# A change to a kernel

A Trainium2 kernel in raw Bass. Each change is traced through the code before it is run; then its result is given, and at the end why.

## The inputs

From the reference program:

~~~python
D_MODEL = 1024
BATCH = 1
SEQ = 512
DEPTH = 2
HEAD_DIM = 64
ROPE_THETA = 10000.0
NORM_EPS = 1e-6
Q_BLOCK = 128
NEG_INF = -1e30
FORCE_SELECT = 1e9
NSA_HEADS = 8
NSA_KV_GROUPS = 2
NSA_HEADS_PER_GROUP = NSA_HEADS // NSA_KV_GROUPS
NSA_CMP_LEN = 32
NSA_CMP_STRIDE = 16
NSA_SEL_LEN = 64
NSA_SEL_TOPK = 16
NSA_WINDOW = 512
NSA_BRANCHES = 3
MOBA_HEADS = 8
MOBA_BLOCK = 256
MOBA_TOPK = 3
MEM_LEN = 256
MEM_HEADS = 4
RET_HEADS = 4
RET_QK_DIM = D_MODEL // RET_HEADS
RET_V_DIM = 2 * D_MODEL // RET_HEADS
RET_CHUNK = 128
NSA_Q_W = NSA_HEADS * HEAD_DIM
NSA_KV_W = NSA_KV_GROUPS * HEAD_DIM
MOBA_W = MOBA_HEADS * HEAD_DIM
MEM_W = MEM_HEADS * HEAD_DIM
RET_QK_W = RET_HEADS * RET_QK_DIM
RET_V_W = RET_HEADS * RET_V_DIM
EVEN_SPLITS = (NSA_Q_W, NSA_KV_W, NSA_KV_W, NSA_KV_W, NSA_KV_W, NSA_KV_W, NSA_KV_W,
               NSA_BRANCHES * NSA_HEADS, NSA_Q_W,
               MOBA_W, MOBA_W, MOBA_W, MOBA_W,
               MEM_W, MEM_W)
DEPTH_2 = 1
ATT_HEADS = 8
def setup_inputs(seed=0):
    out = dict(first_inputs(seed))
    for name, value in second_inputs(seed + 1).items():
        if name != "x":
            out[name + "_2"] = value
    return out
def setup_inputs(seed=0):
    import zlib
    import numpy as np
    out = dict(_drawn_inputs(seed))
    spreads = {}
    factors = {'l0_norm_g': 6.254,
     'l0_nsa_gate_b': 6.514,
     'l0_cmp_pe_k': 8.0,
     'l0_cmp_pe_v': 9.9,
     'mem_norm_g': 8.0,
     'attn_sink_2': 64.0,
     'norm_ple_2': 2.945,
     'l1_norm_g': 8.0}
    for name, (base, spread) in spreads.items():
        noise = np.random.default_rng([zlib.crc32(name.encode()), seed]).standard_normal(out[name].shape)
        drawn = base * np.exp(spread * noise) if base else spread * noise
        out[name] = jnp.asarray(drawn.astype(out[name].dtype))
    for name, factor in factors.items():
        out[name] = (out[name] * factor).astype(out[name].dtype)
    return out
~~~

## The kernel

This version passes the check below. Parts that the changes do not touch are left out, as marked.

~~~python
from contextlib import ExitStack
import numpy as np
import concourse.bass as bass
from concourse import mybir
F32 = mybir.dt.float32
I32 = mybir.dt.int32
ALU = mybir.AluOpType
ACT = mybir.ActivationFunctionType
AX = mybir.AxisListType
P = 128
T = 512
TT = T // P
D = 1024
KD = D // P
# ... lines 15 to 25 left out
CONST = {}
VEC = {}
# ... lines 28 to 89 left out
def build(nc, a, out):
    es = ExitStack()
    with es:
# ... lines 93 to 106 left out
        hT = sb("hT", [P, KD, T])
        pos = sb("pos", [P, 2, T], I32)
        tabs = sb("tabs", [P, 2, T])
        cos, sin = tabs[:, 0, :], tabs[:, 1, :]
        arena = nc.sbuf_base
        fence = sb("arena", [P, NT, T])
        def at(name, tile, shape, dt=F32, skip=0):
            uses[name] = uses.get(name, 0) + 1
            name = name if uses[name] == 1 else f"{name}_{uses[name]}"
            return nc.alloc_sbuf_tensor_at(name, shape, dt, offset=arena + 4 * T * tile + skip)
        ring.extend(at(f"ring{i}", 8 * (i - RING), [P, SLOT]) for i in range(RING, 5))
        ring.append(hT[:, :, :].rearrange("p k n -> p (k n)"))
        def tiles(name, where):
            return [at(f"{name}{i}", t, [P, T])[:, :] for i, t in enumerate(where)]
        def con(name, i=None, n=None):
            at_, width = CONST[name]
            if i is not None:
                at_, width = at_ + i * n, n
            return cst[:, at_:at_ + width]
        def par(name, i=None):
            at_, width = VEC[name]
            return vec[:, at_:at_ + width] if i is None else vec[:, at_ + i:at_ + i + 1]
        ident = con("ident")
        ones = con("ones")
        stored = sem("stored")
        w_loaded = [sem(f"w_loaded{i}") for i in range(WIDE)]
        tiles_done = sem("tiles_done")
        act_evac = sem("act_evac")
        dve_evac = sem("dve_evac")
        act_self = sem("act_self")
        dve_self = sem("dve_self")
        pool_self = sem("pool_self")
        pe_self = sem("pe_self")
        squared, raw_ready, summed = sem("squared"), sem("raw_ready"), sem("summed")
        var_ready, root_ready = sem("var_ready"), sem("root_ready")
        turns_ready, tables_done = sem("turns_ready"), sem("tables_done")
        counts = {"tiles": 0, "act": 0, "dve": 0, "squared": 0, "raw": 0, "norms": 0, "summed": 0, "tables": 0}
        class Own:
            def __init__(self, s):
                self.s, self.n = s, 0
            def __call__(self, ins):
                self.n += 1
                ins.then_inc(self.s, 1)
                return self.n
            def wait(self, eng, n=None):
                if (n or self.n) > 0:
                    eng.wait_ge(self.s, n or self.n)
        actq, dveq, poolq, peq = Own(act_self), Own(dve_self), Own(pool_self), Own(pe_self)
        stream = []
        last_tile = {}
        issued = [0]
        def add_block(w, rows, c0, n):
            kt = rows // P
            assert kt * n <= SLOT
            stream.append((w[:, c0:c0 + n].rearrange("(k p) n -> p k n", p=P), kt, n))
            return len(stream) - 1
        def slot(j):
            e = j - EXP[0][0]
            if e < 0:
                return j % RING
            return (2, 3, 4, EXP[0][0] % RING, (EXP[0][0] + 1) % RING, 5)[e % WIDE]
        def block_ap(j):
            _, kt, n = stream[j]
            return ring[slot(j)][:, 0:kt * n].rearrange("p (k n) -> p k n", k=kt)
        EVEN = {}
        w = a["l0_w_in"]
        for name, c0, n in [("kv1", 512, 512), ("kv2", 1024, 280), ("nq", 0, 512), ("nz", 1304, 512),
                            ("mq", 1816, 512), ("mk", 2328, 512), ("mv", 2840, 512), ("mz", 3352, 512),
                            ("e", 3864, 512)]:
            EVEN[name] = add_block(w, D, c0, n)
        MK0 = add_block(a["l0_w_mem_kv"], D, 0, 512)
        MK1 = add_block(a["l1_w_mem_kv"], D, 0, 512)
        w = a["l0_w_out"]
        WO0 = []
        for c in range(4):
            WO0.append(len(stream))
            stream.append((w[:, c * 256:(c + 1) * 256], 10, 256))
        ODD = [add_block(a["l1_w_in"], D, c * 512, 512) for c in range(13)]
# ... lines 185 to 195 stand in the diff
        WO2 = [add_block(a["w_out_2"][0], D, c * 512, 512) for c in range(2)]
        EXP = []
        for p in range(NE // 2):
            blocks = []
            for w in ("w_exp_gate_2", "w_exp_up_2", "w_exp_down_2"):
                for half in range(2):
                    for e in range(2):
                        blocks.append(add_block(a[w][0, 2 * p + e, half * 512:(half + 1) * 512, :], 512, 0, D))
            EXP.append(blocks)
        WPL = add_block(a["w_ple_2"][0], 256, 0, 1024)
        WPG = [add_block(a["w_ple_gate_2"][0], D, c * 512, 512) for c in range(2)]
        def load_special(sp, j):
# ... lines 208 to 213 stand in the diff
                        sp.dma_start(dst[:, k, :].rearrange("p (i g d) -> p g i d", g=2, i=4)[:, g],
                                     view[:, k, :].rearrange("p (g i d) -> p g i d", g=2, i=4)[:, g]).then_inc(s, 16)
                return
            pairs = view[0:512, :].rearrange("(g i d) n -> g d i n", g=2, i=4)
            for g in range(2):
                sp.dma_start(dst[g * 64:(g + 1) * 64, 0:4, :], pairs[g]).then_inc(s, 16)
# ... lines 220 to 226 stand in the diff
            level[slot(j)] += 16 * (1 if j not in special else 3 if j in WO0 else 16 if j in paired else 2)
            loads_of[j] = level[slot(j)]
        def issue_blocks(sp, upto):
            while issued[0] < min(upto, len(stream)):
                j = issued[0]
                e = j - EXP[0][0]
                last = j - RING if e < 0 else j - WIDE if e >= WIDE else j - 5 if e in (3, 4) else -1
                if last >= 0:
                    sp.wait_ge(tiles_done, last_tile[last])
                if j in special:
                    load_special(sp, j)
                else:
                    sp.dma_start(block_ap(j), stream[j][0]).then_inc(w_loaded[slot(j)], 16)
                issued[0] += 1
        def wait_block(pe, j):
            pe.wait_ge(w_loaded[slot(j)], loads_of[j])
        class Jobs:
            def __init__(self, jobs, banks):
                self.jobs, self.banks, self.t0 = jobs, banks, counts["tiles"]
                self.order = sorted(range(len(jobs)), key=lambda n: (jobs[n].get("late", n), "late" in jobs[n], n))
                self.done_at, self.waited, self.mine = {}, set(), None
                for n in self.order:
                    counts[jobs[n]["eng"]] += 1
                    self.done_at[n] = (act_evac if jobs[n]["eng"] == "act" else dve_evac, counts[jobs[n]["eng"]])
                counts["tiles"] += len(jobs)
                for n, job in enumerate(jobs):
                    if job.get("block") is not None:
                        last_tile[job["block"]] = self.t0 + n + 1
                self.used = [j["block"] for j in jobs if j.get("block") is not None]
            def issue(self, sp, upto=None):
                if self.used and max(self.used) < EXP[0][0]:
                    issue_blocks(sp, upto or min(max(self.used) + RING + 1, EXP[0][0]))
            def out(self, n):
                return self.jobs[n]["out"](bank[self.banks[n % len(self.banks)]])
            def product(self, pe, n, lo=0, hi=99):
                job, nb = self.jobs[n], len(self.banks)
                if lo == 0:
                    if job.get("block") is not None and job["block"] not in self.waited:
                        self.waited.add(job["block"])
                        wait_block(pe, job["block"])
                    if n >= nb:
                        pe.wait_ge(*self.done_at[n - nb])
                    if job.get("after") is not None:
                        pe.wait_ge(*self.done_at[job["after"]])
                    for need in job.get("needs", ()):
                        pe.wait_ge(*need)
                if "columns" in job:
                    mm = job["columns"](pe, self.out(n))
                    hi = lo
                else:
                    mats = job["mats"]
                    hi = min(hi, len(mats))
                    for i in range(lo, hi):
                        if "ready" in job:
                            pe.wait_ge(*job["ready"][i])
                        if "mats_after" in job:
                            pe.wait_ge(*self.done_at[job["mats_after"][i]])
                        mm = pe.matmul(self.out(n), *mats[i], start=i == 0, stop=i == len(mats) - 1)
                    if hi < len(mats):
                        return
                mm.then_inc(tiles_done, 1)
            def take(self, eng, kind, n):
                job = self.jobs[n]
                if job["eng"] == kind:
                    if self.mine is not None and kind == "dve":
                        eng.wait_ge(*self.mine)
                    if kind == "dve":
                        self.mine = self.done_at[n]
                    eng.wait_ge(tiles_done, self.t0 + n + 1)
                    for m in job.get("with", ()):
                        eng.wait_ge(*self.done_at[m])
                    job["evac"](eng, self.out(n), actq if kind == "act" else dveq).then_inc(self.done_at[n][0], 1)
                if kind + "_then" in job:
                    job[kind + "_then"](eng, self.done_at[n])
        def run_products(jobs, begin=None, upto=None, end_sync=None):
            dense = Jobs(jobs, range(6))
            begin = begin or {}
            with nc.Block() as block:
                @block.sync
                def _(sp):
                    if "sync" in begin:
                        begin["sync"](sp)
                    dense.issue(sp, upto)
                    if end_sync is not None:
                        end_sync(sp)
                @block.tensor
                def _(pe):
                    for n in range(len(jobs)):
                        dense.product(pe, n)
                @block.scalar
                def _(act):
                    if "act" in begin:
                        begin["act"](act)
                    for n in dense.order:
                        dense.take(act, "act", n)
                @block.vector
                def _(dve):
                    if "dve" in begin:
                        begin["dve"](dve)
                    for n in dense.order:
                        dense.take(dve, "dve", n)
        def whole(b):
            return b[:, :]
        def to(dst, func=None, scale=1.0):
            def evac(eng, ps, own):
                if own is actq:
                    return eng.activation(dst, ps, func or ACT.Copy, scale=scale)
                if not isinstance(scale, float) or scale != 1.0:
                    return eng.tensor_scalar(dst, ps, scale, None, ALU.mult)
                return eng.tensor_copy(dst, ps)
            return evac
        def times(dst, factor, scale=None):
            def evac(dve, ps, own):
                if scale is None:
                    return dve.tensor_tensor(dst, ps, factor, ALU.mult)
                return dve.scalar_tensor_tensor(dst, ps, scale, factor, ALU.mult, ALU.mult)
            return evac
        def then_act(dst, func):
            def hook(act, done):
                act.wait_ge(*done)
                act.activation(dst, dst, func)
            return hook
        def fm_mats(j, c, src, n=P, kt=KD):
            wb = block_ap(j)
            return [(wb[:, k, c:c + n], src[:, k, :]) for k in range(kt)]
# ... lines 352 to 354 left out
        class Factor:
# ... lines 356 to 363 left out
            def columns_job(self, diag, needs):
# ... lines 365 to 394 left out
                return dict(columns=columns, out=lambda b: b[:, 0:len(self.accs) * nt], eng="dve", evac=evac, act_then=root,
                            needs=needs)
            def row_job(self, diag, i, after, more=None):
# ... lines 398 to 404 left out
                return dict(mats=[(ones, diag[i])], out=lambda b: b[:, 0:n], eng="dve", evac=evac, after=after)
        def squares_of(x, gains, h, gain, sq, accs):
# ... lines 407 to 437 left out
            return dict(act=on_act, add=add, act_then=act_then, dve_then=dve_then,
                        ready=[(raw_ready, r0 + k + 1) for k in range(KD)],
                        summed=(summed, counts["summed"]))
        def turns_of(position, inv, ang, u, kk):
# ... lines 442 to 446 left out
            def on_dve(dve):
# ... lines 448 to 452 left out
                for i, (dst, turn) in enumerate(((cos, 0.25), (sin, 0.0))):
# ... lines 454 to 462 left out
                    dve.tensor_scalar(dst, u, -3.1415925, None, ALU.max).then_inc(turns_ready, 1)
            def on_act(act):
                for i, dst in enumerate((cos, sin)):
                    act.wait_ge(turns_ready, 2 * n - 1 + i)
                    act.activation(dst, dst, ACT.Sin).then_inc(tables_done, 1)
            return dict(dve=on_dve, act=on_act, done=(tables_done, 2 * n))
# ... lines 469 to 577 left out
        NQ, NKC, NVC, NKS, NKW, NZ, MQ, MK, MZ, EQ, EZ = 0, 4, 5, 6, 7, 8, 12, 16, 20, 24, 26
# ... lines 579 to 594 left out
        raw = squares_of(xT, [lambda m: 1.0], hT, lambda m: par("g_l0", m), [xsq], xfac.accs)
# ... lines 596 to 600 left out
        def load_x(sp):
            for c in range(4):
                sp.dma_start(xT[:, 2 * c:2 * c + 2, :], a["xT"][2 * c * P:(2 * c + 2) * P, :]
# ... lines 604 to 635 left out
        jobs = []
        def fm(j, c, tile, scale=1.0):
            jobs.append(dict(block=j, mats=fm_mats(j, c, hT), out=whole, eng="act", evac=to(proj[:, tile, :], None, scale)))
            return len(jobs) - 1
        def fm_row(j, c, tile, func=None, scale=None):
            dst = proj[:, tile, :]
            jobs.append(dict(block=j, mats=fm_mats(j, c, hT), out=whole, eng="dve", evac=times(dst, row, scale)))
            if func is not None:
                jobs[-1]["act_then"] = then_act(dst, func)
        def rotary(tile, src):
# ... lines 646 to 651 left out
            jobs.append(dict(block=None, mats=[(con("rot"), x)], out=whole, eng="dve", evac=evac, after=src))
        def tm(j, c, n, dst, t):
            jobs.append(dict(block=j, mats=tm_mats(j, c, n, hT, t), out=lambda b: b[:, 0:n], eng="act",
                             evac=to(dst, None, xfac.col(t)), **{"with": [cols]}))
# ... lines 656 to 670 left out
        jobs.append(xfac.row_job(xdiag, 0, cols, more=(cos, sin)))
# ... lines 672 to 681 left out
        for t in range(TT):
            jobs.append(dict(block=j, mats=tm_mats(j, 256, 24, hT, t), out=lambda b: b[:, 0:24], eng="dve",
# ... lines 684 to 687 left out
        for i in range(4):
            dst = proj[:, NZ + i, :]
            jobs.append(dict(block=EVEN["nz"], mats=fm_mats(EVEN["nz"], i * P, hT), out=whole, eng="dve",
                             evac=times(dst, row), act_then=then_act(dst, ACT.Silu)))
# ... lines 692 to 714 left out
        for l, j in enumerate((MK0, MK1)):
            for i in range(2):
                jobs.append(dict(block=j, mats=[(block_ap(j)[:, k, i * P:(i + 1) * P], memh[:, k, :]) for k in range(KD)],
                                 out=lambda b: b[:, 0:MEM], eng="dve", evac=times(memk[l][:, i, :], mfac.rows[0])))
            for t in range(2):
                jobs.append(dict(block=j, mats=[(memh[:, k, t * P:(t + 1) * P], block_ap(j)[:, k, 256:512])
# ... lines 721 to 723 left out
        run_products(jobs, begin=dict(sync=load_x, act=begin_act, dve=begin_dve))
# ... lines 725 to 856 left out
        def set_evac(dst, n):
            def evac(dve, ps, r):
                return dve.tensor_tensor(dst, ps[:, 0:n * HD].rearrange("p (h d) -> p h d", d=HD),
# ... lines 860 to 862 left out
        for branch, kt_, v in ((1, NKS, nvs), (2, NKW, nvw)):
            for t in range(TT):
                groups.append(dict(units=units_of(t, [head(NQ + h % 4, h // 4) for h in range(8)],
# ... lines 866 to 869 left out
        for t in range(TT):
            groups.append(dict(units=units_of(t, [head(MQ + h // 2, h % 2) for h in range(8)],
# ... lines 872 to 875 left out
        for t in range(TT):
            groups.append(dict(units=[(head(EQ + h // 2, h % 2)[:, t * P:(t + 1) * P],
# ... lines 878 to 920 left out
        raw = squares_of(xT, [lambda m: 1.0], hT, lambda m: par("g_l1", m), [tiles("l1_sq", range(54, 62))], fac1.accs)
# ... lines 922 to 926 left out
        jobs = []
        for c, j in enumerate(WO0):
            for m in (2 * c, 2 * c + 1):
                jobs.append(dict(block=j, mats=[(block_ap(j)[:, k, (m % 2) * P:(m % 2 + 1) * P], y0[k]) for k in range(10)],
                                 out=whole, eng="dve", evac=add_to(m), act_then=raw["act_then"](m),
                                 dve_then=raw["dve_then"](m)))
        def fm1(j, c, evac, eng, **more):
            jobs.append(dict(block=j, mats=fm_mats(j, c, hT), out=whole, eng=eng, evac=evac, **more))
# ... lines 935 to 957 left out
        for c in range(4):
            for t in range(TT):
                j = ODD[4 + c]
                jobs.append(dict(block=j, mats=tm_mats(j, 0, 512, hT, t), out=whole, eng="act",
                                 evac=to(rv[:, t, c * 512:(c + 1) * 512], None, fac1.col(t)), **{"with": [cols1]}))
        row1 = fac1.rows[0]
        for i in range(16):
            fm1(ODD[8 + i // 4], (i % 4) * P, times(rz[i], row1), "dve", act_then=then_act(rz[i], ACT.Silu))
        for i in range(2):
            fm1(ODD[12], i * P, times(eq[i], row1, 0.125), "dve")
        for i in range(2):
            fm1(ODD[12], 256 + i * P, times(ez[i], row1), "dve", act_then=then_act(ez[i], ACT.Silu))
        run_products(jobs, begin=dict(act=turns["act"], dve=turns["dve"]))
        memo = at("mem_out1", 32, [P, TT, 4, HD])
        groups = [dict(units=[(eq[h // 2][(h % 2) * 64:(h % 2) * 64 + 64, t * P:(t + 1) * P],
# ... lines 973 to 997 left out
        sT = hT[:, 0:4, :]
        ro = hT[:, 4:8, :]
# ... lines 1000 to 1062 left out
                    dve.wait_ge(act_self, a1 + 9)
                    dveq(dve.reciprocal(st, st))
                last_steps(RH - 1)
            @block.scalar
            def _(act):
                for h in range(RH):
                    d1, p1 = first_of[h], p0 + 13 * h
                    if h + 1 < RH:
                        act.wait_ge(dve_self, d1 + TT)
                        act.dma_start(decay[:, :], a["decay"][:, (h + 1) * T:(h + 2) * T])\
                           .then_inc(decay_loaded, 16)
                    for m in range(4):
                        if h > 0:
                            act.wait_ge(dve_self, d1 + TT + 4 + m + 1)
                        act.wait_ge(pe_self, p1 + 4 + m + 1)
                        actq(act.activation(ro[:, m, :], bank[4 + m][:, :], ACT.Copy))
                    for m in range(4):
                        act.wait_ge(dve_self, mean_of[h] + 1 + m)
                        if m >= 2:
                            act.wait_ge(pe_self, p1 + 10 + m - 2)
                        actq(act.activation(rq2[:, m % 2, :], ro[:, m, :], ACT.Square))
                    act.wait_ge(dve_self, mean_of[h] + 5)
                    actq(act.activation(st, st, ACT.Sqrt))
        y1 = rz + ez
        aq = at("aq", 0, [P, 4, T])
        AQ = [aq[:, i, :] for i in range(4)]
        AK, = tiles("ak", (4,))
        av = at("av", 5, [P, TT, P])
        z = at("z", 6, [16, 2, T])
        GQ, GK = tiles("gq", range(12, 16)), tiles("gk", range(16, 20))
        gv = [at(f"gv{t}", w, [P, D]) for t, w in enumerate((8, 10, 20, 22))]
        GR = tiles("gr", range(46, 54))
        GA = tiles("ga", range(38, 46))
        GG = tiles("gg", [24, 25, 26, 27, 54, 55, 56, 57])
        tmp = at("rot_tmp2", 58, [P, 2, T])
        fac2 = Factor("l2", tiles("l2_acc", (33, 34)), tiles("l2_row", (37, 32)))
        diag2 = tiles("l2_diag", (35, 36))
        r1_row, r2_row = fac2.rows
        raw = squares_of(xT, [lambda m: 1.0, lambda m: par("g_fin", m)], hT, lambda m: gfm[:, m:m + 1],
                         [tiles("l2_sq", range(12, 20)), tiles("l2_sqg", range(46, 54))], fac2.accs)
        turns = turns_of(pos[:, 1, :], con("inv2"), *tiles("turn_l2", range(3)))
        res = xT
        def restore(m):
            def hook(dve, done):
                dve.wait_ge(*raw["ready"][m])
                dveq(dve.scalar_tensor_tensor(res[:, m, :], res[:, m, :], par("g_fin", m), r1_row, ALU.mult, ALU.mult))
            return hook
        jobs = []
        for m, j in enumerate(WO1):
            jobs.append(dict(block=j, mats=[(block_ap(j)[:, k, :], y1[k]) for k in range(18)], out=whole, eng="dve",
                             evac=add_to(m), act_then=raw["act_then"](m), dve_then=raw["dve_then"](m)))
        def fm2(name, c, evac, eng, func=None, dst=None):
            j = W2[name]
            jobs.append(dict(block=j, mats=fm_mats(j, c, hT), out=whole, eng=eng, evac=evac))
            if func is not None:
                jobs[-1]["act_then"] = then_act(dst, func)
            return len(jobs) - 1
        def rotary2(x, src):
            def evac(dve, ps, own):
                own(dve.tensor_tensor(tmp[:, 0, :], ps, sin, ALU.mult))
                own(dve.tensor_tensor(tmp[:, 1, :], x, cos, ALU.mult))
                own.wait(dve)
                return dve.tensor_tensor(x, tmp[:, 0, :], tmp[:, 1, :], ALU.add)
            jobs.append(dict(block=None, mats=[(con("rot2"), x)], out=whole, eng="dve", evac=evac, after=src))
        def query2(i):
            jobs.append(dict(block=W2["aq"], mats=fm_mats(W2["aq"], i * P, hT), out=whole, eng="act",
                             evac=to(AQ[i], None, 0.125)))
            return len(jobs) - 1
        c = [query2(0)]
        jobs[-1]["ready"] = raw["ready"]
        cols2 = len(jobs)
        jobs.append(fac2.columns_job(diag2, [raw["summed"]]))
        jobs[cols2]["dve_then"] = lambda dve, done: dve.wait_ge(tables_done, 6)
        c.append(query2(1))
        jobs.append(fac2.row_job(diag2, 1, cols2, more=(cos, sin)))
        jobs.append(fac2.row_job(diag2, 0, cols2))
        c += [query2(2), query2(3)]
        c.append(fm2("akv", 0, to(AK), "act"))
# ... lines 1141 to 1146 stand in the diff
        run_products(jobs, begin=dict(act=turns["act"], dve=turns["dve"]))
# ... lines 1148 to 1157 stand in the diff
            fm2("gk", i * P, times(GK[i], r2_row), "dve")
        for i in range(8):
            jobs[-8 + i]["dve_then"] = restore(i)
        for c in range(2):
            for t in range(TT):
                j = W2[f"gv{c}"]
                jobs.append(dict(block=j, mats=tm_mats(j, 0, 512, hT, t), out=whole, eng="act",
                                 evac=to(gv[t][:, c * 512:(c + 1) * 512], None, fac2.col(t, 1))))
# ... lines 1166 to 1172 stand in the diff
        bst = sb("band_stats", [P, 2, 4, 2])
        b_score, b_peak, b_exp, b_scaled = sem("b_score"), sem("b_peak"), sem("b_exp"), sem("b_scaled")
        b_turn, b_turned, b_value, b_out = sem("b_turn"), sem("b_turned"), sem("b_value"), sem("b_out")
        def reach(t):
            return max(t - 1, 0), min(t + 2, TT)
        def of_pair(x, i):
            return x.rearrange("p (g i) -> p i g", g=2)[:, i]
        with nc.Block() as block:
            @block.sync
            def _(sp):
                for i, name in enumerate(("fwd", "bwd")):
                    sp.dma_start(up[:, i, :], a[f"gla_gate_up_{name}_2"][0]).then_inc(up_loaded, 16)
                dense.issue(sp)
# ... lines 1186 to 1193 stand in the diff
                            pe.wait_ge(b_exp, s)
                        for g in range(2):
                            r = slice(g * 64, (g + 1) * 64)
                            mm = pe.matmul(psum[:, 2 + g, 0:(hi - lo) * P], AQ[i][r, t * P:(t + 1) * P],
                                           AK[r, lo * P:hi * P], start=True, stop=True)
                        mm.then_inc(b_score, 1)
                    if 1 <= s <= NU:
                        n = s - 1
                        lo, hi = reach(units[n][0])
                        pe.wait_ge(b_scaled, n + 1)
                        if n > 0:
                            pe.wait_ge(b_turned, n)
                        for g in range(2):
                            for b in range(hi - lo):
                                mm = pe.transpose(psum[:, 4 + g, b * P:(b + 1) * P], band_p[n % 2][:, g, b * P:(b + 1) * P],
                                                  ident)
                        mm.then_inc(b_turn, 1)
                    if s >= 2:
                        n = s - 2
                        t, i = units[n]
                        lo, hi = reach(t)
                        pe.wait_ge(b_turned, n + 1)
                        if i == 0 and t >= 2:
                            pe.wait_ge(b_out, t - 1)
                        for b in range(hi - lo):
                            for g in range(2):
                                mm = pe.matmul(bank[6 + t % 2][g * 64:(g + 1) * 64, i * P:(i + 1) * P],
                                               av[:, lo + b, g * 64:(g + 1) * 64], band_pt[n % 2][:, g, b * P:(b + 1) * P],
                                               start=b == 0, stop=b == hi - lo - 1)
                        mm.then_inc(b_value, 1)
            @block.vector
# ... lines 1225 to 1231 stand in the diff
                    lo, hi = reach(t)
                    w = (hi - lo) * P
                    nm, tot, es, rv_ = (bst[:, s % 2, x, :] for x in range(4))
                    dve.wait_ge(b_score, s + 1)
                    if t > 0:
                        dveq(dve.tensor_tensor(psum[:, 2:4, 0:P], psum[:, 2:4, 0:P],
                                               con("behind").unsqueeze(1).to_broadcast([P, 2, P]), ALU.add))
                    if t < TT - 1:
                        dveq(dve.tensor_tensor(psum[:, 2:4, w - P:w], psum[:, 2:4, w - P:w],
                                               con("causal").unsqueeze(1).to_broadcast([P, 2, P]), ALU.add))
                    dveq.wait(dve)
                    dveq(dve.tensor_reduce(nm, psum[:, 2:4, 0:w], AX.X, ALU.max, negate=True))
                    dveq.wait(dve)
                    dve.tensor_tensor(nm, nm, of_pair(nsink, i), ALU.min).then_inc(b_peak, 1)
                    dve.wait_ge(b_exp, s + 1)
                    dveq(dve.tensor_tensor(tot, tot, es, ALU.add))
                    dveq.wait(dve)
                    dveq(dve.reciprocal(rv_, tot))
                    dveq.wait(dve)
                    p = band_p[s % 2][:, :, 0:w]
                    dve.tensor_tensor(p, p, rv_.unsqueeze(2).to_broadcast([P, 2, w]), ALU.mult).then_inc(b_scaled, 1)
# ... lines 1253 to 1259 stand in the diff
                        w = (hi - lo) * P
                        act.wait_ge(b_turn, n + 1)
                        if n >= 2:
                            act.wait_ge(b_value, n - 1)
                        act.activation(band_pt[n % 2][:, :, 0:w], psum[:, 4:6, 0:w], ACT.Copy).then_inc(b_turned, 1)
                    if s < NU:
                        t, i = units[s]
                        lo, hi = reach(t)
                        w = (hi - lo) * P
                        nm, tot, es = (bst[:, s % 2, x, :] for x in range(3))
                        act.wait_ge(b_peak, s + 1)
                        if s >= 2:
                            act.wait_ge(b_turn, s - 1)
                        for g in range(2):
                            act.activation(band_p[s % 2][:, g, 0:w], psum[:, 2 + g, 0:w], ACT.Exp, bias=nm[:, g:g + 1],
                                           accum_out=tot[:, g:g + 1])
                        for g in range(2):
                            ins = act.activation(es[:, g:g + 1], par("sink", 4 * g + i), ACT.Exp, bias=nm[:, g:g + 1])
                        ins.then_inc(b_exp, 1)
                    if s >= 2 and units[s - 2][1] == 3:
                        t = units[s - 2][0]
                        act.wait_ge(b_value, s - 1)
                        act.activation(aq[:, :, t * P:(t + 1) * P], bank[6 + t % 2].rearrange("p (i q) -> p i q", i=4),
                                       ACT.Copy).then_inc(b_out, 1)
        jobs = []
        for i in range(8):
            fm2(f"gr{i // 4}", (i % 4) * P, times(GR[i], r2_row), "dve")
        for i in range(8):
            fm2(f"ga{i // 4}", (i % 4) * P, times(GA[i], r2_row), "dve")
        for i in range(8):
            fm2(f"gg{i // 4}", (i % 4) * P, times(GG[i], r2_row), "dve")
        dense = Jobs(jobs, (0, 1))
        la, t1, t2, cum = tiles("gla_scan", range(33, 37))
        sets = [tiles("gla_set", (28, 29, 37)), [pos[:, 0, :].bitcast(F32), pos[:, 1, :].bitcast(F32), *tiles("gla_ke", (62,))]]
        decs = [sb(f"gla_dec{i}", [P, 8]) for i in range(2)]
        am = at("gla_am", 5, [P, TT, P])
        ket = at("gla_ket", 4, [P, TT, P])
        st_ = at("gla_state", 58, [P, 8, 256])
        hsq = [tabs[:, v, :] for v in range(2)]
        X, A, K, O = bank[2], bank[3], bank[4:6], bank[6:8]
        turns = [(h, d) for h in range(4) for d in range(2)]
        NT_ = len(turns)
        zs, z_abs, z_min, lns, sums, decayed, mixed = (sem("zs"), sem("z_abs"), sem("z_min"), sem("lns"), sem("sums"),
                                                       sem("decayed"), sem("mixed"))
        attn_done, am_done, ket_t, ket_out, kv_done, chain = (sem("attn_done"), sem("am_done"), sem("ket_t"),
                                                              sem("ket_out"), sem("kv_done"), sem("chain"))
        inter_done, o_copied, hn_sum, hn_root, hn_out, silued = (sem("inter_done"), sem("o_copied"), sem("hn_sum"),
                                                                 sem("hn_root"), sem("hn_out"), sem("silued"))
        hn_ln, sigmoided = sem("hn_ln"), sem("sigmoided")
        cum3 = cum.rearrange("p (c l) -> p c l", l=64)
        g3 = cum3[:, :, 63:64].to_broadcast([P, 8, 64])
        def c3(x):
            return x.rearrange("p (c l) -> p c l", l=64)
        def bias(n):
            h, d = turns[n]
            return par("bias_f" if d == 0 else "bias_b", h)
        def chunks(n):
            return list(range(8)) if turns[n][1] == 0 else list(range(7, -1, -1))
        def kv_at(i):
            return K[i % 2][:, i // 2 % 2 * 256:i // 2 % 2 * 256 + 256]
        with nc.Block() as block:
            @block.sync
            def _(sp):
                dense.issue(sp)
            @block.tensor
            def _(pe):
                def half(x):
                    if x < 2 * len(jobs):
                        dense.product(pe, x // 2, x % 2 * 4, x % 2 * 4 + 4)
                def gate(n):
                    h, d = turns[n]
                    if n >= 2:
                        pe.wait_ge(ket_out, n - 1)
                    elif n == 1:
                        pe.wait_ge(z_min, 1)
                    pe.matmul(X[:, :], up[:, d, h * P:(h + 1) * P], z[:, d, :], start=True, stop=True).then_inc(zs, 1)
                def head_sums(h):
                    pe.wait_ge(o_copied, 2 * h + 2)
# ... lines 1338 to 1410 left out
            def _(act):
# ... lines 1412 to 1441 left out
                for n, (h, d) in enumerate(turns):
# ... lines 1443 to 1452 left out
                    if n == 3:
                        for i in range(8):
                            act.wait_ge(*dense.done_at[i])
# ... lines 1456 to 1459 left out
            def _(dve):
# ... lines 1461 to 1513 left out
                dense.take(dve, "dve", 0)
                for n, (h, d) in enumerate(turns):
# ... lines 1516 to 1522 left out
                    dense.take(dve, "dve", j)
# ... lines 1524 to 1529 left out
                    dense.take(dve, "dve", j + 1)
# ... lines 1531 to 1534 left out
                    if j + 2 < len(jobs):
                        dense.take(dve, "dve", j + 2)
# ... lines 1537 to 1543 left out
        raw = squares_of(res, [lambda m: 1.0], hT, lambda m: par("g_ffn", m),
                         [tiles("ffn_sq", [28, 29, 30, 31, 56, 57, 58, 59])], ffn.accs)
        router_loaded, ple_loaded = sem("router_loaded"), sem("ple_loaded")
        jobs = []
# ... lines 1548 to 1560 left out
        for m in range(8):
            jobs.append(dict(block=WBA, mats=[(block_ap(WBA)[:, k, m * P:(m + 1) * P], AQ[k]) for k in range(4)],
                             out=whole, eng="dve", evac=times_gate(GA[m], m + 1)))
        for m in range(8):
            j = WBG[m // 4]
            jobs.append(dict(block=j, mats=[(block_ap(j)[:, k, (m % 4) * P:(m % 4 + 1) * P], GR[k]) for k in range(8)],
                             out=whole, eng="dve", evac=times_gate(GG[m], 9 + m, GA[m])))
        for m in range(8):
            j = WO2[m // 4]
            jobs.append(dict(block=j, mats=[(block_ap(j)[:, k, (m % 4) * P:(m % 4 + 1) * P], GA[k]) for k in range(8)],
# ... lines 1571 to 1578 left out
        run_products(jobs, begin=dict(act=small_loads), upto=EXP[0][0] + 3)
# ... lines 1580 to 1617 left out
        with nc.Block() as block:
            @block.sync
            def _(sp):
                issue_blocks(sp, EXP[0][5])
                sp.wait_ge(rows_t, 8)
                issue_blocks(sp, EXP[-1][-1] + WIDE + 1)
            @block.tensor
            def _(pe):
# ... lines 1626 to 1647 left out
                for t in range(TT):
                    for k in range(KD):
                        mm = pe.matmul(bank[0][:, t * NE:(t + 1) * NE], hT[:, k, t * P:(t + 1) * P], wr[:, k, :],
                                       start=k == 0, stop=k == KD - 1)
                mm.then_inc(logit_t, 1)
                for n in range(8):
                    if n >= 4:
                        pe.wait_ge(rows_out, n - 3)
                    for k in range(4):
                        mm = pe.transpose(bank[1 + n % 4][:, k * P:(k + 1) * P],
                                          hT[:, 4 * (n % 2) + k, (n // 2) * P:(n // 2 + 1) * P], ident)
# ... lines 1659 to 1849 left out
        raw = squares_of(res, [lambda m: 1.0], hT, lambda m: par("g_ple", m), [tiles("ple_sq", [32, 33, 34, 35, 36, 37, 48, 49])],
# ... lines 1851 to 1856 left out
        jobs = []
        for m in range(8):
            jobs.append(dict(mats=[(ye[NL % 4][:, m * P:(m + 1) * P], put[NL % 4])], out=whole, eng="dve", evac=add_res(m),
                             act_then=raw["act_then"](m), dve_then=raw["dve_then"](m)))
        for m in range(8):
            jobs.append(dict(block=WPL, mats=[(block_ap(WPL)[:, k, m * P:(m + 1) * P], pT_[:, k, :]) for k in range(2)],
# ... lines 1863 to 1872 left out
        def gate_then(m):
# ... lines 1874 to 1890 left out
            return dict(act_then=on_act, dve_then=on_dve)
        for m in range(8):
            j = WPG[m // 4]
            jobs.append(dict(block=j, mats=fm_mats(j, (m % 4) * P, hT), out=whole, eng="dve",
                             evac=times(gate[m], pfac.rows[0]), **gate_then(m)))
# ... lines 1896 to 1914 left out
        jobs.append(dict(mats=[(ones, ldiag[0])], out=whole, eng="dve", evac=last_evac, after=lcols))
        end_at = (dve_evac, counts["dve"] + sum(j["eng"] == "dve" for j in jobs))
        def store(sp):
            for m in range(KD):
                sp.wait_ge(*((scaled, m + 1) if m < KD - 1 else end_at))
                sp.dma_start(out.rearrange("(k p) n -> p k n", p=P)[:, m, :], last[:, m, :]).then_inc(stored, 16)
            sp.wait_ge(stored, 16 * KD)
        run_products(jobs, end_sync=store)
# ... lines 1923 to 1961 left out
~~~

## The check

Each version is built for the chip and then run in the instruction-level simulator with its race detector on. The run must end, and the outputs must be finite and agree with the reference within bounds. A version can fail by a data race, a semaphore race, a deadlock, NaN or inf, wrong values, a read of memory that it has not written, or a refusal by the build. The simulator fills memory that was never written with NaN and refuses most reads of bytes that still belong to an earlier tile. The race detector takes semaphore waits and drains, with what follows from them, as order. Queue order serves between TensorE's matmuls and transposes, except in the row-tile case below; on another engine it does not order a compute instruction's write after an earlier compute instruction's read, whatever the distance. It also counts as data races, when nothing orders them, two engines on one PSUM bank and 32-partition quadrant, reads included; two matmuls from different row tiles of one tiling mode into one bank and quadrant; and two Pool instructions in which different Q7 cores both read or both write the same 16 partitions, the cores being counted from each operand's start partition. A wait on an engine's compute instruction covers its earlier compute instructions. Most reads of SBUF or PSUM bytes last written under another tensor's name are refused, padding included.

## Change 1, to the kernel above

~~~diff
--- before.py
+++ after.py
@@ -185,11 +185,12 @@
         WO1 = [add_block(a["l1_w_out"], 18 * P, c * 128, 128) for c in range(8)]
         W2 = {}
         w = a["w_in_2"][0]
-        for name, c0, n in [("aq", 0, 512), ("akv", 512, 256), ("z", 3840, 32), ("gq", 768, 512), ("gk", 1280, 512),
+        for name, c0, n in [("aq", 0, 512), ("akv", 512, 256), ("gq", 768, 512), ("gk", 1280, 512),
                             ("gv0", 1792, 512), ("gv1", 2304, 512), ("gr0", 2816, 512), ("gr1", 3328, 512),
                             ("ga0", 3872, 512), ("ga1", 4384, 512), ("gg0", 4896, 512),
                             ("gg1", 5408, 512)]:
             W2[name] = add_block(w, D, c0, n)
+        stream[W2["akv"]] = (w, KD, 288)
         WBA = len(stream)
         stream.append((a["w_branch_attn_2"][0], 4, 1024))
         WBG = [add_block(a["w_branch_gla_2"][0], D, c * 512, 512) for c in range(2)]
@@ -208,6 +209,11 @@
             dst = block_ap(j)
             view, kt, n = stream[j]
             s = w_loaded[slot(j)]
+            if j == W2["akv"]:
+                for c0, c1, at_ in ((512, 768, 0), (3840, 3872, 256)):
+                    sp.dma_start(dst[:, :, at_:at_ + c1 - c0],
+                                 view[:, c0:c1].rearrange("(k p) n -> p k n", p=P)).then_inc(s, 16)
+                return
             if j in paired:
                 for g in range(2):
                     for k in range(kt):
@@ -220,7 +226,7 @@
             if kt > 4:
                 sp.dma_start(dst[:, 4:kt, :], view[512:kt * P, :].rearrange("(k p) n -> p k n", p=P)).then_inc(s, 16)
         paired = {EVEN["nq"], EVEN["nz"], W2["aq"]}
-        special = set(WO0) | {WBA} | paired
+        special = set(WO0) | {WBA, W2["akv"]} | paired
         loads_of = {}
         level = [0] * WIDE
         for j in range(len(stream)):
@@ -1141,6 +1147,10 @@
         for t in range(TT):
             jobs.append(dict(block=W2["akv"], mats=tm_mats(W2["akv"], 128, 128, hT, t), out=lambda b: b[:, 0:128], eng="act",
                              evac=to(av[:, t, :], None, fac2.col(t, 1)), **{"with": [cols2]}))
+        for i in range(2):
+            j = W2["akv"]
+            jobs.append(dict(block=j, mats=fm_mats(j, 256 + 16 * i, hT, 16), out=lambda b: b[0:16, :], eng="dve",
+                             evac=times(z[:, i, :], r2_row[0:16, :])))
         for i in range(4):
             rotary2(AQ[i], c[i])
         rotary2(AK, c[4])
@@ -1148,10 +1158,6 @@
         up = at("gla_up", 30, [16, 2, 512])
         up_loaded = sem("up_loaded")
         jobs = []
-        for i in range(2):
-            j = W2["z"]
-            jobs.append(dict(block=j, mats=fm_mats(j, 16 * i, hT, 16), out=lambda b: b[0:16, :], eng="dve",
-                             evac=times(z[:, i, :], r2_row[0:16, :])))
         for i in range(4):
             fm2("gq", i * P, times(GQ[i], r2_row, float(P) ** -0.5), "dve")
         for i in range(4):
@@ -1166,7 +1172,7 @@
         dense = Jobs(jobs, (0, 1))
         units = [(t, i) for t in range(TT) for i in range(4)]
         NU = len(units)
-        assert NU + 2 == len(jobs)
+        assert NU == len(jobs)
         band_p = [at(f"band_p{i}", 58, [P, 2, 384], skip=3072 * i) for i in range(2)]
         band_pt = [at(f"band_pt{i}", 33, [P, 2, 384], skip=3072 * i) for i in range(2)]
         nsink = sb("nsink", [P, 8])
@@ -1186,8 +1192,8 @@
             @block.tensor
             def _(pe):
                 for s in range(NU + 2):
-                    dense.product(pe, s)
                     if s < NU:
+                        dense.product(pe, s)
                         t, i = units[s]
                         lo, hi = reach(t)
                         if s > 0:
@@ -1225,7 +1231,8 @@
             def _(dve):
                 dveq(dve.tensor_scalar(nsink[:, :], par("sink"), -1.0, None, ALU.mult))
                 for s in range(NU + 2):
-                    dense.take(dve, "dve", s)
+                    if s < NU:
+                        dense.take(dve, "dve", s)
                     if s >= NU:
                         continue
                     t, i = units[s]
@@ -1253,7 +1260,8 @@
             @block.scalar
             def _(act):
                 for s in range(NU + 2):
-                    dense.take(act, "act", s)
+                    if s < NU:
+                        dense.take(act, "act", s)
                     if 1 <= s <= NU:
                         n = s - 1
                         lo, hi = reach(units[n][0])
~~~

### Trace

1. The hunks, in order.
- Stream list: `"z"` leaves the loop, so the blocks after `akv` move down one index; `stream[W2["akv"]] = (w, KD, 288)` widens that block.
- `load_special`: a branch for `akv` with two DMAs, to columns 0 to 255 and 256 to 287 of the slot, on `w_loaded[slot(j)]`.
- `special` gains `W2["akv"]`, which alters `level` and `loads_of`.
- First layer-2 job list: two z jobs before the rotary jobs (bank index, `tiles_done`, `dve_evac`, tiles 6 and 7).
- Band job list: the two z jobs go, and the assert becomes `NU == len(jobs)`.
- Band PE, DVE and ACT loops: `product` and `take` only for `s < NU`.

2. The widened block. `block_ap` takes `ring[slot(j)][:, 0:kt * n]` with 8 × 288 = 2304 elements; `add_block` already admits 8 × 512 = 4096 under `kt * n <= SLOT`. The source is `w = a["w_in_2"][0]`, full width, and `view[:, c0:c1].rearrange("(k p) n -> p k n", p=P)` gives [128, 8, 256] and [128, 8, 32]. The destinations are `dst[:, :, 0:256]` and `dst[:, :, 256:288]`. All 288 columns are covered, and the column numbers 3840 to 3872 are those of the old z block. The last dim is contiguous on both sides, and the partition is dim 0. Nothing unwritten is read.

3. Does the count match? `16 * (1 if j not in special else 3 if j in WO0 else 16 if j in paired else 2)` gives 32 for `akv`, since it is neither in `WO0` nor in `paired`. Two DMAs each add 16. Both share a semaphore in flight; the Trainium skill's DMA page warns that intermediate values prove nothing, but PE waits for the full sum of both. The next load of that slot first waits `tiles_done` of a tile whose product followed `wait_block`, so its increments cannot help meet this wait. Closed.

4. Index shift. The constant RING is in the left-out lines. The slot tuple `(2, 3, 4, EXP[0][0] % RING, ...)` and `e in (3, 4)` with `j - 5` fit RING = 2: expert 3 is EXP0+3, its predecessor EXP0-2, and both have slot EXP0 % 2. Expert 4 follows EXP0-1 in the other slot. An odd shift swaps slots 0 and 1 for everything after `akv`, yet these formulas are relative to EXP0 and hold for either parity. `loads_of` is recomputed from `level` in stream order. `EXP[0][5]`, `EXP[0][0] + 3` and WPL are indices that move along. No printed line names ring slot 0 or 1 outright.

5. Refill of the `akv` slot. In the first run `max(self.used)` is `W2["akv"]`, so blocks up to akv+2 (gq, gk) are issued. gq waits `last_tile[aq]`; gk waits `last_tile[akv]`. The constructor sets `last_tile[job["block"]] = self.t0 + n + 1` over all jobs, so akv's value is now the second z job's. Could gk overwrite columns 256 to 287 before the z products read them? No: the wait covers the later tile. `akv` itself waits for WO1[7], two back. In the band run, gv0 waits gq, gv1 waits gk, gr0 waits gv0, gr1 waits gv1; all of those have a last tile by then. No wait has a missing key.

6. First job list, numbered: WO1 0 to 7; q0 8; columns 9; q1 10; rows 11 and 12; q2, q3 13 and 14; AK 15; av 16 to 19; z 20 and 21; rotary 22 to 26. Banks are n % 6: z in 2 and 3, rotary in 4, 5, 0, 1, 2. `pe.wait_ge(*self.done_at[n - nb])` makes 20 wait for 14 (ACT), 21 for 15, 22 for 16, 26 for 20. So bank reuse is ordered, and each group starts with `start=i == 0`. Job 26 writes all 128 partitions of bank 2 with start, after DVE has read partitions 0 to 15.

7. Operands of the z products: `fm_mats(j, 256 + 16 * i, hT, 16)` gives stationary [128, 16], columns 256 to 271 and 272 to 287, moving hT [128, 512], output 16 × 512 in one bank. Is hT complete? q0 at n=8 carries `raw["ready"]` for every k and precedes on the PE queue. The block wait was made at job 15 by `self.waited`. Legal and ready.

8. The z evacuation. `times(z[:, i, :], r2_row[0:16, :])` has one PSUM input and one SBUF input on partition 0. Is `r2_row` written and ordered? It is `fac2.rows[1]`, made by `row_job(diag2, 1, ...)`, job 11; the body is left out, but the old z jobs read the same row. DVE order does not make a same-engine read safe (the Trainium skill's VectorE page), so a wait is needed: `take` does `eng.wait_ge(*self.mine)`, and at job 20 `mine` is `done_at[12]`, which covers job 11. Closed.

9. Who else owns tiles 6 and 7? `z` takes 2 × 2048 bytes there. aq is 0 to 3, AK 4, av 5, turn_l2 0 to 2, l2_sq 12 to 19, l2_sqg 46 to 53, rows 37 and 32, accs 33 and 34, diags 35 and 36, tmp 58 and 59. The places of `rz` and `ez` are left out. If y1 holds tile 6 or 7, PE reads it in jobs 0 to 7; the z write waits `tiles_done` of job 20, and a wait on PE covers its earlier instructions. That closes the write after read even in that case.

10. Does z survive to `gate`, which reads `z[:, d, :]`? The band block writes GQ 12 to 15, GK 16 to 19, gv 8 to 11 and 20 to 23, up 30 and 31, band_pt 33 to 35, band_p 58 to 60, and aq 0 to 3. None touches 6 or 7, and ring slot 2 (tiles 0 to 7) is first issued in the later run with `upto=EXP[0][0] + 3`. z keeps its name and its data.

11. Rotary after z. Job 22 waits `mine` = done of 21, which covers job 11's writes of cos and sin; `after=src` holds PE until AQ[i] is done. No cycle: z waits on ACT jobs 14 and 15, which need only earlier products.

12. Band jobs: gq 4 + gk 4 + gv 8 = 16, and NU = 16, so the assert holds. `jobs[-8 + i]` runs after gk with exactly eight entries, so restore(i) lands on jobs 0 to 7 as before relative to gq and gk. Its r1_row in tile 37 is untouched in this block, and its xT is not read by another engine there.

13. Band loops. At s=0 PE does product 0, score 0; DVE takes job 0. At s=8 ACT waits for product 8; PE reaches it after step 7, which needs b_exp 7 (ACT step 6), b_scaled 7 (DVE step 6), b_turned 6 (ACT step 6), then done of job 6 (DVE step 6). ACT step 7 needs b_turn 7 and b_peak 8, both reachable without ACT step 8. At s=15 product 15 waits for job 13, taken at ACT step 13. At s=16 and 17 all three engines skip the job; PE still does transpose 15 and values 14 and 15, ACT the turns and copies. Products, takes and counted totals match, so later `t0` values stay right. No deadlock.

14. Weighing: no fault was found. The riskiest new access is the z write into tiles 6 and 7 during the projection run, closed by `eng.wait_ge(tiles_done, self.t0 + n + 1)` for earlier PE reads and by `eng.wait_ge(*self.mine)` for `r2_row`. Some risk rests in left-out lines that could depend on slot parity. The forecast is a pass.

Verdict before the run: it passes the check (chance of passing: 91 in 100).

### Result

The version passed the check. It also gave the right result on a Trainium2 chip.

## Why change 1 passed

A near version failed with a data race:

~~~text
RaceCondition: Single-core race (core 0)
READ(ring1) without proper synchronization with prior op WRITE(ring1) that updates w_loaded1 to 640, but this READ only waited on w_loaded1 >= 624. The prior op is SDMA packets on HWDGE queue of SP (qSPDynamicHW) engines 0,1,2,3,4,5,6,7,8,9,10,11,12,13,14,15 (#97 on engine 0).
Prior Instruction I-6008 :  SP DMACopy wait:S[tiles_done]>=153 out=[dt.float32@ring1_set:[[4096, 128], [512, 8], [1, 512]]] in=[dt.float32@in_w_in_2_set+1280:[[5920, 128], [757760, 8], [1, 512]]] queue=qSPDynamicHW mode=Copy oob_is_err=True cce_op=AluOpType.bypass single_packet=False ant_dge_precooked=True  update:S[w_loaded1]+=16
[cut]
~~~

From that version to this one (the hunks that bear on the fault; 4 others are left out):

~~~diff
--- before.py
+++ after.py
@@ -1148,4 +1148,8 @@
             jobs.append(dict(block=W2["akv"], mats=tm_mats(W2["akv"], 128, 128, hT, t), out=lambda b: b[:, 0:128], eng="act",
                              evac=to(av[:, t, :], None, fac2.col(t, 1)), **{"with": [cols2]}))
+        for i in range(2):
+            j = W2["akv"]
+            jobs.append(dict(block=j, mats=fm_mats(j, 256 + 16 * i, hT, 16), out=lambda b: b[0:16, :], eng="dve",
+                             evac=times(z[:, i, :], r2_row[0:16, :])))
         for i in range(4):
             rotary2(AQ[i], c[i])
@@ -1155,8 +1159,4 @@
         up_loaded = sem("up_loaded")
         jobs = []
-        for i in range(2):
-            j = W2["akv"]
-            jobs.append(dict(block=j, mats=fm_mats(j, 256 + 16 * i, hT, 16), out=lambda b: b[0:16, :], eng="dve",
-                             evac=times(z[:, i, :], r2_row[0:16, :])))
         for i in range(4):
             fm2("gq", i * P, times(GQ[i], r2_row, float(P) ** -0.5), "dve")
~~~

The weak point is the refill of the ring slot that `akv` uses while its 32 new columns are still needed. The constructor of `Jobs` keeps the reuse safe: `last_tile[job["block"]] = self.t0 + n + 1`, which `issue_blocks` turns into `sp.wait_ge(tiles_done, last_tile[last])`. With the z jobs in the projection list, as jobs 20 and 21, `last_tile` for `akv` is the second z product. `gk`, two blocks later in the same slot, therefore loads after both z products.

The near version had the z jobs in the next list. The projection run already issues up to `max(self.used) + RING + 1`, so `gk` was issued when `last_tile` still named the last `av` product. The message fits: the write starts at `in_w_in_2_set+1280`, the `gk` columns, after `S[tiles_done]>=153`, and raises `w_loaded1` to 640. The read had waited only for 624, 16 less; it is cut off, but likely is a z product behind `wait_block` for `akv`.

The deciding rule comes from the code: a block's release tile is known only for lists already constructed. In the kernel before the change z had its own block, whose only readers were in one list.

The trace in hindsight. Step 5 decided it: it asked whether `gk` could overwrite columns 256 to 287 and closed that with `last_tile`, the very point at which the near version fails. Step 4 rested on the left-out `RING`; the message, with `akv` and `gk` both in `ring1` two blocks apart, fits its value of 2. Step 8 rested on the left-out body of `row_job`, and step 9 on the left-out places of `rz` and `ez`. The pass settles for the check the doubt about slot parity after the one-block shift and the z write into tiles 6 and 7; the chip run gave the right result too.

To carry over. When a product that reads a streamed weight block moves to another job list, check that the block's release tile already counts that product when the next load into the same ring slot is issued.
